# A change to a kernel

A Trainium2 kernel in raw Bass. Each change is traced through the code before it is run; then its result is given, and at the end why.

## The inputs

From the reference program:

~~~python
D_MODEL = 1024
BATCH = 1
SEQ = 256
DEPTH = 2
GRID_W = 64
CTX_LEN = 256
N_EVEN = (DEPTH + 1) // 2
N_ODD = DEPTH // 2
N_MOD = 6
FNET_GROUPS = 4
FNET_GROUP_DIM = 128
FNET_WIDTH = FNET_GROUPS * FNET_GROUP_DIM
NA_HEADS = 8
NA_HEAD_DIM = 64
NA_WIDTH = NA_HEADS * NA_HEAD_DIM
NA_KH_MAX = 8
NA_KW = 16
EVEN_IN_WIDTH = FNET_WIDTH + 3 * NA_WIDTH
EVEN_MIX_WIDTH = FNET_WIDTH + NA_WIDTH
GQA_Q_HEADS = 12
GQA_KV_HEADS = 3
GQA_HEAD_DIM = 64
GQA_Q_WIDTH = GQA_Q_HEADS * GQA_HEAD_DIM
GQA_KV_WIDTH = GQA_KV_HEADS * GQA_HEAD_DIM
Q_BLOCK = 128
ROPE_THETA = 10000.0
S5_GROUPS = 16
S5_GROUP_DIM = 16
S5_WIDTH = S5_GROUPS * S5_GROUP_DIM
S5_STATE = 64
S5_DT_MIN = 0.001
S5_DT_MAX = 0.1
ODD_IN_WIDTH = GQA_Q_WIDTH + 2 * GQA_KV_WIDTH + S5_WIDTH
ODD_MIX_WIDTH = GQA_Q_WIDTH + S5_WIDTH
D_FF_DENSE = 2816
N_EXPERTS = 8
TOP_K = 2
D_FF_EXPERT = 3584
EPS = 1e-6
NEG_INF = -1e30
kernel_name = 'hybrid_fourier_natten_gqa_s5_moe_dit'
~~~

The reference program's inputs, by name, type and shape:

~~~text
x: float32 [1, 256, 1024]
c: float32 [1, 1024]
ctx: float32 [1, 256, 1024]
c_ctx: float32 [1024]
ev_mod_w: float32 [1, 1024, 6144]
ev_mod_b: float32 [1, 6144]
ev_norm_mix: float32 [1, 1024]
ev_norm_ffn: float32 [1, 1024]
ev_w_in: float32 [1, 1024, 2048]
ev_q_gain: float32 [1, 64]
ev_k_gain: float32 [1, 64]
ev_rpb: float32 [1, 8, 15, 31]
ev_w_out: float32 [1, 1024, 1024]
ev_ffn_w1: float32 [1, 1024, 2816]
ev_ffn_w3: float32 [1, 1024, 2816]
ev_ffn_w2: float32 [1, 2816, 1024]
od_mod_w: float32 [1, 1024, 6144]
od_mod_b: float32 [1, 6144]
od_norm_mix: float32 [1, 1024]
od_norm_ffn: float32 [1, 1024]
od_w_in: float32 [1, 1024, 1408]
od_q_gain: float32 [1, 64]
od_k_gain: float32 [1, 64]
od_s5_a_re: float32 [1, 2, 16, 64]
od_s5_a_im: float32 [1, 2, 16, 64]
od_s5_log_step: float32 [1, 2, 16]
od_s5_b_re: float32 [1, 2, 16, 64, 16]
od_s5_b_im: float32 [1, 2, 16, 64, 16]
od_s5_c_re: float32 [1, 2, 16, 16, 64]
od_s5_c_im: float32 [1, 2, 16, 16, 64]
od_s5_d: float32 [1, 256]
od_s5_glu_w: float32 [1, 256, 256]
od_s5_glu_b: float32 [1, 256]
od_w_out: float32 [1, 1024, 1024]
od_router_w: float32 [1, 1024, 8]
od_router_b: float32 [1, 8]
od_exp_w1: float32 [1, 8, 1024, 3584]
od_exp_w3: float32 [1, 8, 1024, 3584]
od_exp_w2: float32 [1, 8, 3584, 1024]
~~~

## The kernel

This version passes the check below. Parts that the changes do not touch are left out, as marked.

~~~python
from contextlib import ExitStack
import numpy as np
import concourse.bass as bass
from concourse import mybir
F32 = mybir.dt.float32
F32R = mybir.dt.float32r
I32 = mybir.dt.int32
ALU = mybir.AluOpType
ACT = mybir.ActivationFunctionType
AX = mybir.AxisListType.X
P = 128
D = 1024
DC = D // P
SEQ = CTX = 256
GRID_W = 64
LAT_TILES, TILES = SEQ // P, (SEQ + CTX) // P
TOK = SEQ + CTX
HD = 64
NA_HEADS, NA_KW, NA_DR = 8, 16, 15
ROWS = SEQ // GRID_W
QH, KVH = 12, 3
S5_GROUPS, S5_DIM, S5_STATE = 16, 16, 64
PAIRS = S5_GROUPS // 2
UNITS = 2 * PAIRS
FF = 2816
FC = FF // P
NE, FE = 8, 3584
EC = FE // P
EPS = 1e-6
# ... lines 30 to 35 stand in the diff
S_OUT_O = S_IN_O + 4
S_MOE = S_OUT_O + 2
W13_SLOTS, W2_SLOTS = EC // 2, EC // 4
GATHER_AT = 8
E_UNITS = 2 * (W13_SLOTS + W2_SLOTS)
AHEAD = 3
F_UNITS = 2 * (UP_SLOTS + DOWN_SLOTS)
PASSES = ((0, 0), (0, 1), (1, 0))
RES_FFN = 8 * len(FG)
C_ID, C_REV, C_TRI, C_ONE, C_IOTA, C_MASK, C_COS, C_SIN = 0, 128, 256, 384, 512, 640, 704, 832
C_ALL = 960
V_COND, V_NORM, V_MODB, V_ARE, V_AIM, V_STEP, V_D, V_GLUB = 0, 16, 48, 144, 160, 176, 192, 194
V_HEAD, V_RB, V_RW, V_ALL = 196, 452, 460, 524
H_EQ, H_EK, H_OQ, H_OK = range(4)
M_SH1, M_SC1, M_G1, M_SH2, M_SC2, M_G2 = range(0, 48, 8)
S_R, S_PW = 21, 22
ROUND = 12582912.0
LN2_PARTS = (0.693359375, float(np.log(2) - 0.693359375))
TURN_PARTS = (6.28125, 0.0019340515136718750, float(2 * np.pi - 6.28125 - 0.0019340515136718750))
def constants():
    c = np.zeros((P, C_ALL), np.float32)
    i = np.arange(P)
# ... lines 58 to 62 left out
    q, k = (i % GRID_W)[:, None], np.arange(GRID_W)[None, :]
    start = np.clip(q - NA_KW // 2, 0, GRID_W - NA_KW)
    c[:, C_MASK:C_MASK + GRID_W] = np.where((k >= start) & (k < start + NA_KW), 0.0, -1e30)
    freq = 10000.0 ** (-np.arange(HD // 4, dtype=np.float32) / np.float32(HD // 4))
    for t in range(LAT_TILES):
        tok = t * P + i
        ang = np.concatenate([(tok // GRID_W)[:, None].astype(np.float32) * freq,
                              (tok % GRID_W)[:, None].astype(np.float32) * freq], 1).astype(np.float32)
        cos, sin = np.cos(ang), np.sin(ang)
        c[:, C_COS + t * HD:C_COS + (t + 1) * HD] = np.repeat(cos, 2, 1)
        c[:, C_SIN + t * HD:C_SIN + (t + 1) * HD] = np.stack([-sin, sin], 2).reshape(P, HD)
    return c
def dft_constants():
    n = np.arange(SEQ)
    ang = 2 * np.pi * ((n[:, None] * n[None, :]) % SEQ) / SEQ
    tok = np.concatenate([np.cos(ang), np.sin(ang)], 1).reshape(2, P, 2 * SEQ).transpose(1, 0, 2)
    n = np.arange(P)
    ang = 2 * np.pi * ((n[:, None] * n[None, :]) % P) / P
    ch = np.concatenate([np.cos(ang), -np.sin(ang)], 1) / np.sqrt(SEQ * P)
    return np.concatenate([tok.reshape(P, 4 * SEQ), ch], 1).astype(np.float32)
def build(nc, a, out):
    ctx = ExitStack()
    with ctx:
        def sb(name, shape, dt=F32):
            return ctx.enter_context(nc.sbuf_tensor(name, shape, dt))
        def sem(name):
            return ctx.enter_context(nc.semaphore(name))
        bank = [ctx.enter_context(nc.psum_tensor(f"bank{i}", [P, 512], F32)) for i in range(8)]
        with nc.sbuf_tensor("ring", [P, HALVES, HALF], F32) as ring:
            pass
        with nc.sbuf_tensor("rest", [P, HALVES, HALF], F32R) as rest:
            pass
        sb("held_ring", [P, HALVES, HALF])
        with nc.sbuf_tensor("rows", [P, 6 * D], F32) as rows:
            pass
        WR = sb("WR", [P, HALVES, HALF], F32R)
        X = sb("X", [P, TILES, D])
        with ExitStack() as mixing:
            def mix(name, shape, dt=F32):
                return mixing.enter_context(nc.sbuf_tensor(name, shape, dt))
            S = mix("S", [P, 6656])
            HT = mix("HT", [P, 4096])
            B = mix("B", [P, FC * TOK])
        with ExitStack() as dense:
            def ffn(name, shape, dt=F32):
                return dense.enter_context(nc.sbuf_tensor(name, shape, dt))
            GF = ffn("GF", [P, 2, D])
# ... lines 110 to 112 left out
            with nc.sbuf_tensor("gTr", [P, 2, max(FG), TOK], F32R) as gTr:
                pass
            xnf = ffn("xnf", [P, TILES, D])
        with ExitStack() as moe:
            def exp(name, shape, dt=F32):
                return moe.enter_context(nc.sbuf_tensor(name, shape, dt))
# ... lines 119 to 137 left out
        hT = HT[:, :].rearrange("p (c t) -> p c t", c=DC)
        xn = B[:, 0:TILES * D].rearrange("p (t d) -> p t d", t=TILES)
        hn = B[:, 0:4 * TOK * 4].rearrange("p (n t c) -> p n t c", n=4, t=TILES)
        oT = B[:, 2048:2048 + DC * TOK].rearrange("p (c t) -> p c t", c=DC)
        G = S[:, 0:2 * D].rearrange("p (s d) -> p s d", s=2)
# ... lines 143 to 171 left out
        lo = [S[:, 1024 + 256 * i:1280 + 256 * i].rearrange("p (u n) -> p u n", u=UNITS) for i in range(2)]
# ... lines 173 to 181 left out
        pick = B[:, 2048:4352].rearrange("p (t e s) -> p t e s", t=2, e=NE + 1)
        gTall = B[:, 4352:6400].rearrange("p (e t) -> p e t", e=NE)
        gpick = B[:, 6400:8448].rearrange("p (t e s) -> p t e s", t=2, e=NE)
# ... lines 185 to 188 left out
        half_landed = [sem(f"half{i}_landed") for i in range(HALVES)]
# ... lines 190 to 216 left out
        y5_ready, y5_gelu, glu_landed, glu_psum, glu_sig, ssm_ready = (
            sem("y5_ready"), sem("y5_gelu"), sem("glu_landed"), sem("glu_psum"), sem("glu_sig"), sem("ssm_ready"))
        logits, top_gap, top_exp, sel_ready, ranks, flag_ready = (
            sem("logits"), sem("top_gap"), sem("top_exp"), sem("sel_ready"), sem("ranks"), sem("flag_ready"))
        pick_ready, gpick_turned, gta_act, gta_dve = (
            sem("pick_ready"), sem("gpick_turned"), sem("gta_act"), sem("gta_dve"))
        e_gather, xf_act, xf_dve, xe_hi, xe_lo, e_silu, e_gated, e_turned, heT_hi, heT_lo = (
            sem("e_gather"), sem("xf_act"), sem("xf_dve"), sem("xe_hi"), sem("xe_lo"), sem("e_silu"),
            sem("e_gated"), sem("e_turned"), sem("heT_hi"), sem("heT_lo"))
        y_act, y_dve, e_scatter, e_added, gte_ready = (
            sem("y_act"), sem("y_dve"), sem("e_scatter"), sem("e_added"), sem("gte_ready"))
        final_ready, halves_reused = sem("final_ready"), sem("halves_reused")
        out_done = sem("out_done")
        block = ctx.enter_context(nc.Block())
        def part(i, h, n=HALF):
            return (WR if i == 0 else rest)[:, h % HALVES, 0:n]
        def slot(i):
# ... lines 234 to 240 stand in the diff
                F_SLOTS.append(("up", n))
                F_ORDER += [("up", n, m) for m in range(2)]
            for d in range(2):
                F_SLOTS.append(("down", q, d))
                F_ORDER += [("down", q, d, kh) for kh in range(2)]
        def read(i):
            if i < S_IN_E:
                return mod_psum, i + 1
            if i < S_MOD[1]:
                return in_psum, 4 * (i - S_IN_E + 1)
            if i < S_OUT_E:
                return mod_psum, 12 + i - S_MOD[1] + 1
            if i < S_FFN:
                return res_psum, 4 * (i - S_OUT_E + 1)
            if i < S_IN_O:
                return unit_done, 2 * (i - S_FFN + 1)
# ... lines 257 to 263 stand in the diff
            what = F_ORDER[g]
            return HALF if what[0] == "up" else FG[what[1]] // 2 * 512
        MOD_FILL = []
        for n in range(12):
            cuts = (0, 4, 8) if n < 4 else (0, 3, 6, 8)
            MOD_FILL += [(n, range(x, y)) for x, y in zip(cuts, cuts[1:])]
        NORMS = [(0, M_SH1, M_SC1, 4, 0), (0, M_SH2, M_SC2, 4, 8),
                 (1, M_SH1, M_SC1, 4, 8 + RES_FFN), (1, M_SH2, M_SC2, 2, 12 + RES_FFN)]
        def XN(q):
            return xnf if q == 1 else xn
        GATES = [(0, M_G1, 2), (0, M_G2, 2), (1, M_G1, 1), (1, M_G2, 1)]
        qT, kT = hT[:, 0:4], hT[:, 4:8]
        def even_jobs():
            jobs = []
            for h in range(NA_HEADS):
                rows = slice(64 * (h % 2), 64 * (h % 2) + HD)
                for t in range(2):
                    jobs.append((qT[rows, h // 2, t * P:(t + 1) * P], kT[rows, h // 2, :], TOK,
                                 [hn[:, 3, k, h * HD:(h + 1) * HD] for k in range(4)], h % 2, h, 0))
            for h in range(NA_HEADS):
                rows = slice(64 * (h % 2), 64 * (h % 2) + HD)
                for t in range(2, 4):
                    jobs.append((qT[rows, h // 2, t * P:(t + 1) * P], kT[rows, h // 2, SEQ:], CTX,
                                 [hn[:, 3, 2 + k, h * HD:(h + 1) * HD] for k in range(2)], h % 2, h, 1))
            return jobs
        EVEN_JOBS = even_jobs()
        ODD_JOBS = [(qTo[64 * (h % 2):64 * (h % 2) + HD, h // 2, t * P:(t + 1) * P],
                     kTo[64 * (h % 2):64 * (h % 2) + HD, h // 4, :], TOK,
                     [vn[:, k, (h // 4) * HD:(h // 4 + 1) * HD] for k in range(4)], h % 2, h, 0)
                    for h in range(QH) for t in range(2)]
# ... lines 294 to 351 stand in the diff
                        sp.wait_ge(*read(S_MOE - RING + u // 2))
                    expert_half(0, NE * rnd, u, rnd > 0)
                with sp.Fori(0, NE - 1) as e:
                    for u in range(HALVES, E_UNITS):
                        expert_half(e, e + NE * rnd, u, True)
                    for u in range(HALVES):
                        expert_half(e + 1, e + 1 + NE * rnd, u, True)
                for u in range(HALVES, E_UNITS):
                    expert_half(NE - 1, NE - 1 + NE * rnd, u, True)
            expert_weights(0)
            sp.wait_ge(flag_ready, 1)
            crowded = sp.value_load(flag[0:1, 0:1], min_val=0, max_val=1)
            with sp.If(crowded > 0):
                expert_weights(1)
            for t in range(LAT_TILES):
                sp.wait_ge(final_ready, 2 * (t + 1))
                sp.dma_start(out[0, t * P:(t + 1) * P, :], X[:, t, :]).then_inc(out_done, 16)
            sp.wait_ge(out_done, 16 * LAT_TILES)
        @block.tensor
        def _(pe):
            def modulation():
                pe.wait_ge(cond_ready, 1)
                pe.wait_ge(cst_landed, 16)
                for n in range(13):
                    if n < 12:
# ... lines 377 to 379 left out
                        w = slot(n).rearrange("p (k n) -> p k n", k=DC)
# ... lines 381 to 392 left out
            def modulation_part(n, chunks):
                if chunks[0] == 0:
                    if n == 0:
                        pe.wait_ge(four_o, 8)
                    wait_slot(pe, S_MOD[1] + n)
                    pe.wait_ge(mod_row, 12 + n)
                w = slot(S_MOD[1] + n).rearrange("p (k n) -> p k n", k=DC)
# ... lines 400 to 408 left out
            def norm_turn(q):
                tiles = NORMS[q][3]
                pe.wait_ge(xn_ready, sum(NORMS[i][3] for i in range(q + 1)))
# ... lines 412 to 423 left out
            def w_in_even():
                wait_ht(0)
                for j in range(16):
                    n, t = divmod(j, 4)
                    if t == 0:
                        wait_slot(pe, S_IN_E + n)
# ... lines 430 to 434 left out
                    w = slot(S_IN_E + n).rearrange("p (k n) -> p k n", k=DC)
                    for c in range(DC):
                        mm = pe.matmul(bank[4 + j % 4][:, :], hT[:, c, t * P:(t + 1) * P], w[:, c, :],
                                       start=(c == 0), stop=(c == DC - 1))
                    mm.then_inc(in_psum, 1)
            def qk_turn_even():
                for j in range(8):
                    n, c = divmod(j, 4)
# ... lines 443 to 450 left out
            def fourier():
# ... lines 452 to 454 left out
                for u in range(9):
                    if u < 8:
                        s, g = divmod(u, 4)
# ... lines 458 to 504 left out
            def gate_rows(q):
                layer, m, streams = GATES[q]
                k = 2 * sum(GATES[i][2] for i in range(q))
# ... lines 508 to 520 left out
            def w_out(slot0, tiles, oTv, r0):
                for half in range(2):
                    wait_slot(pe, slot0 + half)
                    w = slot(slot0 + half).rearrange("p (k n) -> p k n", k=DC)
                    for t in range(tiles):
                        r = r0 + half * tiles + t
# ... lines 527 to 532 left out
            def dense_swiglu(r0):
                for u, what in enumerate(F_ORDER):
                    pe.wait_ge(split_lo, u + 1)
                    if what[0] == "up":
                        n, m = what[1:]
                        w = [part(i, 2 * S_FFN + u).rearrange("p (k n) -> p k n", k=DC) for i in range(2)]
# ... lines 539 to 542 left out
                        if u and F_ORDER[u - 1][0] == "down":
                            q = F_ORDER[u - 1][1]
                            pe.wait_ge(res_gated, r0 + 8 * (q + 1))
                        for f in range(2):
                            for c in range(DC):
                                if u == 0 and f == 0:
                                    pe.wait_ge(ht_lo, c + 1)
                                for x, (i, j) in enumerate(PASSES):
# ... lines 551 to 553 left out
                    else:
                        q, d, kh = what[1:]
                        k0, ks = sum(FG[:q]), FG[q] // 2
                        w = [part(i, 2 * S_FFN + u, ks * 512).rearrange("p (k n) -> p k n", k=ks) for i in range(2)]
                        if kh == 0:
                            if d == 0 and q:
                                pe.wait_ge(res_gated, r0 + 8 * q - 4)
                            if d == 1:
                                pe.wait_ge(g_full, k0 + FG[q])
                        for k in range(ks):
                            c = ks * kh + k
                            if d == 0:
                                pe.wait_ge(g_lo, k0 + c + 1)
                            for t in range(TILES):
                                for x, (i, j) in enumerate(PASSES):
                                    mm = pe.matmul(bank[t + (4 if d == 0 else 0)][:, :],
                                                   gTr[:, i, c, t * P:(t + 1) * P], w[j][:, k, :],
                                                   start=(c == 0 and x == 0), stop=(c == FG[q] - 1 and x == 2))
# ... lines 572 to 576 left out
            fourier()
            pe.wait_ge(qk_act, 4)
            pe.wait_ge(qk_dve, 4)
            attention(EVEN_JOBS, 0)
            modulation_turn()
            gate_rows(0)
            pe.wait_ge(o_ready, len(EVEN_JOBS) // 2)
            pe.wait_ge(four_o, 8)
            w_out(S_OUT_E, 4, oT, 0)
            norm_turn(1)
            gate_rows(1)
            dense_swiglu(8)
            def w_in_odd():
                wait_ht(2)
                for i, (n, t) in enumerate(IN_JOBS):
                    if t == 0:
                        wait_slot(pe, S_IN_O + n)
                    if i >= 4:
                        pe.wait_ge(*((in_normed, i + 5) if i - 4 < 8 else (in_copied, i + 1)))
                    w_ = IN_COLS[n][1]
                    w = slot(S_IN_O + n)[:, 0:DC * w_].rearrange("p (k n) -> p k n", k=DC)
                    for c in range(DC):
                        mm = pe.matmul(bank[4 + i % 4][:, 0:w_], hT[:, c, t * P:(t + 1) * P], w[:, c, :],
                                       start=(c == 0), stop=(c == DC - 1))
                    mm.then_inc(in_psum, 1)
            def turn_odd():
                for jj in range(10):
                    j = 8 + jj
                    if jj == 0:
                        pe.wait_ge(head_ready, 12)
                    if jj == 3:
                        pe.wait_ge(head_ready, 16)
                    if jj == 6:
                        pe.wait_ge(in_copied, 16)
                    pe.wait_ge(qk_act if j % 2 == 0 else qk_dve, j // 2)
                    for t in range(4):
                        o = bank[j % 2][:, t * P:(t + 1) * P]
                        if jj < 3:
                            mm = pe.transpose(o, qn[:, t % 2, (2 * jj + t // 2) * P:(2 * jj + t // 2 + 1) * P], ident)
                        elif jj < 6:
                            mm = pe.transpose(o, kn[:, t, jj - 3, :, :].rearrange("p b d -> p (b d)"), ident)
                        elif jj < 8:
                            mm = pe.transpose(o, un[:, (t + 2) % 4, (jj - 6) * P:(jj - 5) * P], ident)
# ... lines 620 to 623 left out
            def s5():
# ... lines 625 to 636 left out
                for k in range(UNITS + 1):
                    if k < UNITS:
                        j, d = divmod(k, 2)
# ... lines 640 to 646 left out
                    if k >= 1:
                        j, d = divmod(k - 1, 2)
                        r, u = 32 * (j % 4), PAIRS * d + j
                        pe.wait_ge(s5_s, k)
                        for i, c in enumerate((C5[0], C5neg, C5[1], C5[1])):
# ... lines 652 to 670 left out
            w_out(S_OUT_O, 2, oTo, 8 + RES_FFN)
# ... lines 672 to 674 left out
            for t in range(2):
                for c in range(DC):
                    mm = pe.matmul(bank[2][:, 8 * t:8 * t + 8], hT[:, c, t * P:(t + 1) * P],
# ... lines 678 to 682 left out
            for o, parts in ((0, [(tri, 0)]), (8, [(one, 0), (tri, 1)]), (16, [(one, 0), (one, 1)])):
                for k, (m, t) in enumerate(parts):
                    mm = pe.matmul(bank[3][:, o:o + 8], m, sel[:, 8 * t:8 * t + 8], start=(k == 0),
                                   stop=(k == len(parts) - 1))
            mm.then_inc(ranks, 1)
            def gather(e, n):
                pe.wait_ge(e_added, 4 * n + 1)
                for h in range(2):
                    for j in range(4):
                        c = 4 * h + j
                        for t in range(2):
                            mm = pe.matmul(bank[6 + h][:, j * P:(j + 1) * P], xn[:, t, c * P:(c + 1) * P],
                                           pick[:, t, bass.ds(e, 1), :].rearrange("p o s -> p (o s)"),
                                           start=(t == 0), stop=(t == 1))
                    mm.then_inc(e_gather, 1)
            def turn_hidden(n, m):
                pe.wait_ge(e_gated, 2 + W13_SLOTS * n + m + 1)
                pe.wait_ge(heT_lo, W13_SLOTS * n + m + 1)
# ... lines 701 to 703 left out
            def expert(e, rnd):
                n = e + NE * rnd
                g = F_UNITS + E_UNITS * n
                pe.wait_ge(xe_lo, n + 1 + rnd)
                for u in range(E_UNITS):
                    pe.wait_ge(split_lo, g + u + 1)
                    w = [part(i, 2 * S_MOE + u) for i in range(2)]
                    if u < 2 * W13_SLOTS:
                        m, kh = divmod(u, 2)
                        if kh == 0:
                            pe.wait_ge(e_gated, W13_SLOTS * n + m + 1)
                        for k in range(4):
                            for x, (i, j) in enumerate(PASSES):
# ... lines 717 to 723 left out
                    else:
                        v = u - 2 * W13_SLOTS
                        pe.wait_ge(heT_lo, 2 + W13_SLOTS * n + v + 1)
                        for k in range(2):
                            c = 2 * v + k
                            for h in range(2):
                                for x, (i, j) in enumerate(PASSES):
                                    mm = pe.matmul(bank[4 + h][:, :], heTr[:, i, c, :],
                                                   w[j][:, D * k + 512 * h:D * k + 512 * h + 512],
                                                   start=(c == 0 and x == 0), stop=(c == EC - 1 and x == 2))
                        mm.then_inc(unit_done, 1)
                        if v == 0:
                            turn_hidden(n, W13_SLOTS - 1)
# ... lines 737 to 741 left out
                for k in range(4):
                    h, t = divmod(k, 2)
# ... lines 744 to 749 left out
            def experts(rnd):
# ... lines 751 to 753 left out
                gather(0, NE * rnd)
# ... lines 755 to 763 left out
                with pe.Fori(0, NE) as e:
                    expert(e, rnd)
            experts(0)
            pe.wait_ge(flag_ready, 1)
            crowded = pe.value_load(flag[0:1, 0:1], min_val=0, max_val=1)
            with pe.If(crowded > 0):
                experts(1)
        @block.scalar
        def _(act):
# ... lines 773 to 775 left out
            act.dma_start(X[:, 2:4, :], a["ctx"][0].rearrange("(t p) d -> p t d", p=P)).then_inc(x_landed, 16)
# ... lines 777 to 795 left out
            def modulate(q):
                layer, sh, sc = NORMS[q][0:3]
                act.wait_ge(coef_ready, q + 1)
                for c in range(0, DC, 2):
# ... lines 800 to 802 left out
                    dst = hf[:, c % 4, :] if q == 1 else hT[:, c, :]
                    for s in range(NORMS[q][3] // 2):
                        ins = act.activation(dst[:, s * SEQ:(s + 1) * SEQ], bank[c % 4][:, s * SEQ:(s + 1) * SEQ],
# ... lines 806 to 813 left out
            for j in range(16):
                n, t = divmod(j, 4)
# ... lines 816 to 823 left out
            for j in range(0, 8, 2):
                act.wait_ge(qk_turned, j + 1)
                act.activation(hT[:, j, :], bank[0][:, :], ACT.Copy).then_inc(qk_act, 1)
# ... lines 827 to 849 left out
                        act.activation(pT[:, (k // 2) % 2, 0:keys // P, (k % 2) * P:(k % 2 + 1) * P],
                                       bank[3 + k % 2][:, 0:keys].rearrange("p (k q) -> p k q", q=P),
                                       ACT.Copy).then_inc(pt_ready, 1)
            def gate_rows(q):
                layer, m, streams = GATES[q]
                k = 2 * sum(GATES[i][2] for i in range(q))
                if q:
                    act.wait_ge(res_gated, [0, 8, 8 + RES_FFN, 12 + RES_FFN][q])
                if q % 2 == 0:
                    act.wait_ge(prob_turned, len(EVEN_JOBS) + (len(ODD_JOBS) if q else 0))
                for s in range(streams):
                    for half in range(2):
                        act.wait_ge(gate_psum, k + 1)
                        g = (G[:, s, :], GF[:, s, :], G[:, s, :], G2)[q]
                        act.activation(g[:, half * 512:(half + 1) * 512], bank[7][:, :],
                                       ACT.Copy).then_inc(gate_ready, 1)
                        k += 1
# ... lines 867 to 873 stand in the diff
                act.activation(part(0, h, n), ring[:, h % HALVES, 0:n], ACT.Copy).then_inc(split_hi, 1)
            act.wait_ge(mod_turned, 2)
            for g in range(2):
                split(g, 2 * S_FFN + g)
            squares(1)
            modulate(1)
            gate_rows(1)
            for g in range(2, AHEAD):
                split(g, 2 * S_FFN + g)
            for u, what in enumerate(F_ORDER):
                if u + AHEAD < F_UNITS:
                    split(u + AHEAD, 2 * S_FFN + u + AHEAD)
                if what[0] == "down":
                    continue
                n, m = what[1:]
                if m == 0:
# ... lines 890 to 894 left out
                else:
                    for f in range(2):
                        act.wait_ge(g_full, 2 * n + f + 1)
                        act.activation(gTr[:, 0, (2 * n + f) % max(FG), :], gf[:, f, :], ACT.Copy).then_inc(g_hi, 1)
# ... lines 899 to 904 left out
            for i, (n, t) in enumerate(IN_JOBS):
# ... lines 906 to 910 left out
                w_ = (512, 256, 192)[n]
# ... lines 912 to 915 left out
                act.activation(sqo[:, i % 2, 0:w_], ps[:, 0:w_], ACT.Square).then_inc(in_squared, 1)
                if n == 2:
                    act.activation(vn[:, t, :], ps[:, 192:384], ACT.Copy).then_inc(in_copied, 1)
                root(hss[:, 0:w_ // HD])
            for j in range(8, 18, 2):
                act.wait_ge(qk_turned, j + 1)
                jj = j - 8
                dst = (HT[:, 512 * jj:512 * jj + 512] if jj < 6 else uT[(jj - 6) // 2][:, jj % 2, :])
                act.activation(dst, bank[0][:, :], ACT.Copy).then_inc(qk_act, 1)
            act.dma_start(gluw, a["od_s5_glu_w"][0].rearrange("(k p) n -> p k n", p=P)).then_inc(glu_landed, 16)
            act.wait_ge(s5_turned, 1)
            act.activation(BT[0], bank[2][:, :], ACT.Copy).then_inc(s5_bt_act, 1)
            act.wait_ge(y5_ready, 1)
            act.activation(y5s[:, :, :], y5[:, :, :], ACT.Gelu_apprx_tanh).then_inc(y5_gelu, 1)
            act.wait_ge(glu_psum, 1)
            for m in range(2):
                ins = act.activation(y5[:, m, :], bank[6][:, m * SEQ:(m + 1) * SEQ], ACT.Sigmoid,
                                     bias=vec[:, V_GLUB + m:V_GLUB + m + 1])
# ... lines 934 to 940 stand in the diff
            gate_rows(2)
            split_unit(0, 0)
            split_unit(0, 1)
            squares(3)
            modulate(3)
            gate_rows(3)
            for u in range(2, AHEAD + 1):
                split_unit(0, u)
            act.wait_ge(top_gap, 1)
            act.activation(s5v[:, R_T, 4:6], s5v[:, R_T, 2:4], ACT.Exp).then_inc(top_exp, 1)
            def tasks(n, u, rnd):
                g = F_UNITS + E_UNITS * n
                if u < 2 * W13_SLOTS and u % 2 == 1:
                    m = u // 2
                    act.wait_ge(unit_done, g + u + 1)
                    act.activation(sile[:, m % 2, :], bank[m % 2][:, 0:256], ACT.Silu).then_inc(e_silu, 1)
                    if m >= 1:
                        turned(n, m - 1)
                if u == 2 * W13_SLOTS:
                    turned(n, W13_SLOTS - 1)
                if u == 2 * W13_SLOTS + GATHER_AT:
                    gathered(n + rnd + 1)
                if u == E_UNITS - 1:
                    act.wait_ge(unit_done, g + E_UNITS)
# ... lines 965 to 974 left out
            def turned(n, m):
                act.wait_ge(e_turned, W13_SLOTS * n + m + 1)
                act.activation(heTr[:, 0, 2 * m:2 * m + 2, :], bank[2 + m % 2][:, 0:2 * P]
                               .rearrange("p (c s) -> p c s", c=2), ACT.Copy).then_inc(heT_hi, 1)
            def expert(n, rnd, last):
                for u in range(1, E_UNITS):
                    if u + AHEAD < E_UNITS:
                        split_unit(n, u + AHEAD)
                    elif not last:
                        split_unit(n + 1, u + AHEAD - E_UNITS)
# ... lines 985 to 987 left out
            def experts(rnd):
# ... lines 989 to 992 left out
                gathered((NE + 1) * rnd)
                for u in range(AHEAD + 1) if rnd else ():
                    split_unit(NE * rnd, u)
                with act.Fori(0, NE - 1) as e:
                    expert(e + NE * rnd, rnd, False)
                expert(NE - 1 + NE * rnd, rnd, True)
            experts(0)
            act.wait_ge(flag_ready, 1)
            crowded = act.value_load(flag[0:1, 0:1], min_val=0, max_val=1)
            with act.If(crowded > 0):
                experts(1)
        @block.vector
        def _(dve):
# ... lines 1006 to 1033 left out
            def normed(q):
                tiles = NORMS[q][3]
                dve.wait_ge(square_sum, sum(NORMS[i][3] for i in range(q + 1)))
                rsqrt_mean(rstd[:, 0:tiles], ss[:, 0:tiles], D)
# ... lines 1038 to 1040 left out
            def modulate(q):
                layer, sh = NORMS[q][0:2]
                for c in range(1, DC, 2):
# ... lines 1044 to 1046 left out
                    dst = hf[:, c % 4, :] if q == 1 else hT[:, c, :]
                    for s in range(NORMS[q][3] // 2):
                        ins = dve.tensor_scalar(dst[:, s * SEQ:(s + 1) * SEQ], bank[c % 4][:, s * SEQ:(s + 1) * SEQ],
# ... lines 1050 to 1056 left out
            def gated_sum(half_tiles, r0, banks, buf, gate, wait):
                dve.wait_ge(gate_ready, wait)
                for k, (half, t) in enumerate(half_tiles):
                    r = r0 + k
# ... lines 1061 to 1081 left out
            for j in range(4, 12):
                n, t = divmod(j, 4)
# ... lines 1084 to 1092 left out
            for j in range(1, 8, 2):
                dve.wait_ge(qk_turned, j + 1)
                dve.tensor_copy(hT[:, j, :], bank[1][:, :]).then_inc(qk_dve, 1)
            for u in range(8):
                s, g = divmod(u, 4)
# ... lines 1098 to 1137 left out
            def split(g):
                h, n = 2 * S_FFN + g, unit_width(g)
                dve.wait_ge(split_hi, g + 1)
                dve.tensor_tensor(part(1, h, n), ring[:, h % HALVES, 0:n], part(0, h, n).bitcast(F32),
# ... lines 1142 to 1151 left out
            for u, what in enumerate(F_ORDER):
                if u + AHEAD < F_UNITS:
                    split(u + AHEAD)
                if what[0] == "up" and what[2] == 1:
                    n = what[1]
# ... lines 1157 to 1162 left out
                    for f in range(2):
                        c = (2 * n + f) % max(FG)
# ... lines 1165 to 1167 left out
                if what[0] == "down" and what[3] == 1:
                    q, d = what[1:3]
# ... lines 1170 to 1176 left out
            for i, (n, t) in enumerate(IN_JOBS[:8]):
                heads = (8, 4, 3)[n]
                w_ = heads * HD
                dve.wait_ge(in_squared, 8 + i + 1)
                dve.tensor_reduce(hss[:, 0:heads], sqo[:, i % 2, 0:w_].rearrange("p (h d) -> p h d", d=HD), AX,
# ... lines 1182 to 1184 left out
                dst = (kn[:, t, :, 0, :] if n == 2 else
                       qn[:, t, 512 * n:512 * n + w_].rearrange("p (h d) -> p h d", d=HD))
                dve.tensor_tensor(dst, bank[4 + i % 4][:, 0:w_].rearrange("p (h d) -> p h d", d=HD),
# ... lines 1188 to 1190 left out
            for j in range(9, 18, 2):
                dve.wait_ge(qk_turned, j + 1)
                jj = j - 8
                dst = (HT[:, 512 * jj:512 * jj + 512] if jj < 6 else uT[(jj - 6) // 2][:, jj % 2, :])
                dve.tensor_copy(dst, bank[1][:, :]).then_inc(qk_dve, 1)
# ... lines 1196 to 1198 left out
            for k in range(UNITS):
                j, d = divmod(k, 2)
# ... lines 1201 to 1234 left out
            def split_unit(n, u):
                h = 2 * S_MOE + u
                dve.wait_ge(split_hi, F_UNITS + E_UNITS * n + u + 1)
                dve.tensor_tensor(part(1, h), ring[:, h % HALVES, :], part(0, h).bitcast(F32),
# ... lines 1239 to 1249 left out
            def wide(x):
                return x.unsqueeze(2).to_broadcast([P, 2, NE])
            top = s5v[:, R_T, :]
            dve.memset(acc[:, :, :], 0.0)
            dve.memset(pick[:, :, NE, :], 0.0)
# ... lines 1255 to 1257 left out
            step(dve.tensor_tensor(R(R_L), bank[2][:, 0:16].rearrange("p (t e) -> p t e", t=2),
                                   vec[:, V_RB:V_RB + 8].unsqueeze(1).to_broadcast([P, 2, NE]), ALU.add))
            step(dve.tensor_scalar(R(R_C), cst[:, C_IOTA:C_IOTA + 8].unsqueeze(1).to_broadcast([P, 2, NE]),
                                   -1.0, float(NE), ALU.mult, ALU.add))
            for k, (src, hot) in enumerate(((R_L, R_O1), (R_L2, R_O2))):
                step(dve.tensor_reduce(top[:, 8 + 2 * k:10 + 2 * k], R(src), AX, ALU.max))
                step(dve.tensor_tensor(R(R_EQ), R(src), wide(top[:, 8 + 2 * k:10 + 2 * k]), ALU.is_equal))
# ... lines 1265 to 1285 left out
            def tasks(n, u, rnd):
                g = F_UNITS + E_UNITS * n
                if u < 2 * W13_SLOTS and u % 2 == 1:
                    m = u // 2
                    dve.wait_ge(e_silu, W13_SLOTS * n + m + 1)
# ... lines 1291 to 1294 left out
                if u == 2 * W13_SLOTS:
                    turned(n, W13_SLOTS - 1)
                if u == 2 * W13_SLOTS + GATHER_AT:
                    gathered(n + rnd + 1)
                if u == E_UNITS - 1:
                    dve.wait_ge(unit_done, g + E_UNITS)
                    dve.tensor_copy(ye[:, 512:1024], bank[5][:, :]).then_inc(y_dve, 1)
            def turned(n, m):
                dve.wait_ge(heT_hi, W13_SLOTS * n + m + 1)
# ... lines 1304 to 1315 left out
            def scattered(n):
                for k in range(4):
                    h, t = divmod(k, 2)
# ... lines 1319 to 1321 left out
            def expert(n, rnd, last):
                for u in range(1, E_UNITS):
                    if u + AHEAD < E_UNITS:
                        split_unit(n, u + AHEAD)
                    elif not last:
                        split_unit(n + 1, u + AHEAD - E_UNITS)
# ... lines 1328 to 1331 left out
            def experts(rnd):
                iota, rank = cst[:, C_IOTA:C_IOTA + P], (R_POS, R_POS2)[rnd]
                for table, times in ((pick, R_SEL), (gpick, R_GATE)):
                    for e in range(NE):
# ... lines 1336 to 1344 left out
                gathered((NE + 1) * rnd)
                for u in range(AHEAD + 1) if rnd else ():
                    split_unit(NE * rnd, u)
                with dve.Fori(0, NE - 1) as e:
                    expert(e + NE * rnd, rnd, False)
                expert(NE - 1 + NE * rnd, rnd, True)
# ... lines 1351 to 1353 left out
            experts(0)
            crowded = dve.value_load(flag[0:1, 0:1], min_val=0, max_val=1)
            with dve.If(crowded > 0):
                experts(1)
# ... lines 1358 to 1364 left out
        def _(pool):
# ... lines 1366 to 1370 left out
            def residual(half_tiles, r0, buf):
                for k, (half, t) in enumerate(half_tiles):
                    r = r0 + k
# ... lines 1374 to 1388 left out
            step(pool.tensor_scalar(V(4), V(3), float(1 / np.log(2)), ROUND, ALU.mult, ALU.add))
            step(pool.tensor_scalar(V(4), V(4), -ROUND, None, ALU.add))
            for part in LN2_PARTS:
                step(pool.tensor_scalar(V(5), V(4), -part, None, ALU.mult))
# ... lines 1393 to 1406 left out
            step(pool.tensor_scalar(K_, V(6), 1.0 / (2 * np.pi), ROUND, ALU.mult, ALU.add))
            step(pool.tensor_scalar(K_, K_, -ROUND, None, ALU.add))
            for part in TURN_PARTS:
                step(pool.tensor_scalar(V(20), K_, -part, None, ALU.mult))
# ... lines 1411 to 1418 left out
            for _ in range(8):
# ... lines 1420 to 1434 left out
            for j in range(8):
                n, t = divmod(j, 4)
# ... lines 1437 to 1441 left out
            def load_bias(h):
                for t in range(2):
                    for q in range(2):
                        row = 2 * t + q
                        src = bass.AP(a["rpb"].tensor, (h * NA_DR + 7 - row) * RPB_PAD,
                                      [[1, GRID_W], [RPB_PAD, ROWS], [1, GRID_W]])
                        pool.dma_start(bias_raw[64 * q:64 * q + 64, h % 2, t * SEQ:(t + 1) * SEQ]
                                       .rearrange("p (r c) -> p r c", r=ROWS), src).then_inc(bias_landed[h % 2], 16)
# ... lines 1450 to 1464 left out
            for q in range(len(FG)):
# ... lines 1466 to 1468 left out
            for i, (x, y, op) in enumerate(((0, 1, ALU.subtract), (1, 0, ALU.add))):
# ... lines 1470 to 1479 left out
            for tab in (lo, hi):
                for i in range(2):
                    step(pool.memset(tab[i][:, :, 0:1], 1.0 - i))
            for k in range(9):
                row = S_PW
                tab, m = (lo, 1 << k) if k < 4 else (hi, 1 << (k - 4))
# ... lines 1486 to 1489 left out
            for i, (n, t) in enumerate(IN_JOBS[:8]):
# ... lines 1491 to 1511 left out
            for k in range(UNITS):
                j, d = divmod(k, 2)
                u = PAIRS * d + j
                h = [x[:, u, :].unsqueeze(2).to_broadcast([P, 32, 16]) for x in hi]
                l = [x[:, u, :].unsqueeze(1).to_broadcast([P, 32, 16]) for x in lo]
# ... lines 1517 to 1528 left out
            def experts(rnd):
                pool.wait_ge(gta_act, 2 * (rnd + 1))
                pool.wait_ge(gta_dve, 2 * (rnd + 1))
                with pool.Fori(0, NE) as e:
                    n = e + NE * rnd
                    pool.wait_ge(e_gather, 2 * (n + rnd) + 4)
                    pool.tensor_copy(gTe[:, :], gTall[:, bass.ds(e, 1), :]
                                     .rearrange("p o t -> p (o t)")).then_inc(gte_ready, 1)
            experts(0)
            pool.wait_ge(flag_ready, 1)
            crowded = pool.value_load(flag[0:1, 0:1], min_val=0, max_val=1)
            with pool.If(crowded > 0):
                experts(1)
_OUTS = [((1, SEQ, D), "float32")]
def host_layout(inp):
    f = {k: np.ascontiguousarray(np.asarray(v)) for k, v in inp.items()}
    v = np.zeros((P, V_ALL), np.float32)
    def cols(x):
        return x.reshape(-1, P).T
    v[:, V_COND:V_COND + 16] = np.stack([cols(f["c"][0]), cols(f["c_ctx"])], 2).reshape(P, 16)
    for q, n in enumerate(("ev_norm_mix", "ev_norm_ffn", "od_norm_mix", "od_norm_ffn")):
        v[:, V_NORM + 8 * q:V_NORM + 8 * q + 8] = cols(f[n][0])
    for q, n in enumerate(("ev_mod_b", "od_mod_b")):
        v[:, V_MODB + 48 * q:V_MODB + 48 * q + 48] = cols(f[n][0])
    def states(x):
        return x.reshape(2, PAIRS, 2 * S5_STATE).transpose(2, 0, 1).reshape(P, UNITS)
    v[:, V_ARE:V_ARE + 16] = states(f["od_s5_a_re"][0])
    v[:, V_AIM:V_AIM + 16] = states(f["od_s5_a_im"][0])
    v[:, V_STEP:V_STEP + 16] = states(np.repeat(f["od_s5_log_step"][0][:, :, None], S5_STATE, 2))
    v[:, V_D:V_D + 2] = cols(f["od_s5_d"][0])
    v[:, V_GLUB:V_GLUB + 2] = cols(f["od_s5_glu_b"][0])
    for q, n in enumerate(("ev_q_gain", "ev_k_gain", "od_q_gain", "od_k_gain")):
        v[:, V_HEAD + HD * q:V_HEAD + HD * (q + 1)] = f[n][0][None, :]
    v[:, V_RW:V_RW + 64] = f["od_router_w"][0].reshape(DC, P, NE).transpose(1, 0, 2).reshape(P, 64)
    v[:, V_RB:V_RB + 8] = f["od_router_b"][0][None, :]
    rpb = np.zeros((NA_HEADS, NA_DR, RPB_PAD), np.float32)
    rpb[:, :, 63 - (NA_KW - 1):63 + NA_KW] = f["ev_rpb"][0][:, :, ::-1]
    bb = np.zeros((2, 2, S5_STATE, UNITS, 2, S5_DIM), np.float32)
    cc = np.zeros((2, 2, S5_STATE, UNITS, 2, S5_DIM), np.float32)
    for part, s in enumerate(("re", "im")):
        for g in range(2):
            bb[part, g, :, :, g, :] = (f[f"od_s5_b_{s}"][0].reshape(2, PAIRS, 2, S5_STATE, S5_DIM)[:, :, g]
                                       .transpose(2, 0, 1, 3).reshape(S5_STATE, UNITS, S5_DIM))
            cc[part, g, :, :, g, :] = (f[f"od_s5_c_{s}"][0].reshape(2, PAIRS, 2, S5_DIM, S5_STATE)[:, :, g]
# ... lines 1573 to 1580 stand in the diff
    import concourse.bacc as bacc
    from concourse.bass_utils import run_bass_kernel_spmd
    nc = bacc.Bacc("TRN2", target_bir_lowering=False, num_devices=1)
    arrays = host_layout(inputs)
    a = {n: nc.dram_tensor(f"in_{n}", x.shape, mybir.dt.from_np(x.dtype), kind="ExternalInput").ap()
         for n, x in arrays.items()}
    out = nc.dram_tensor("out_0", _OUTS[0][0], F32, kind="ExternalOutput").ap()
    build(nc, a, out)
    r = run_bass_kernel_spmd(nc, [{f"in_{n}": x for n, x in arrays.items()}], core_ids=[0])
    return r.results[0]["out_0"]
~~~

## The check

Each version is built for the chip and then run in the instruction-level simulator with its race detector on. The run must end, and the outputs must be finite and agree with the reference within bounds. A version can fail by a data race, a semaphore race, a deadlock, NaN or inf, wrong values, a read of memory that it has not written, or a refusal by the build. The simulator fills memory that was never written with NaN and refuses most reads of bytes that still belong to an earlier tile.

## Change 1, to the kernel above

~~~diff
--- before.py
+++ after.py
@@ -30,6 +30,7 @@
 RPB_PAD = 127
 RING, HALVES, HALF = 3, 6, 2048
 FG = [6, 6, 6, 4]
+IN_COLS = [(0, 512), (512, 256), (768, 384), (1152, 256)]
 UP_SLOTS, DOWN_SLOTS = FC // 2, 2 * len(FG)
 S_MOD, S_IN_E, S_OUT_E, S_FFN = [0, 16], 12, 28, 30
 S_IN_O = S_FFN + UP_SLOTS + DOWN_SLOTS
@@ -234,7 +235,7 @@
             return ring[:, 2 * (i % RING):2 * (i % RING) + 2, :].rearrange("p h n -> p (h n)")
         def wait_slot(eng, i):
             for h in (2 * i, 2 * i + 1):
-                eng.wait_ge(half_landed[h % HALVES], 32 * (h // HALVES + 1))
+                eng.wait_ge(half_landed[h % HALVES], 16 * (h // HALVES + 1))
         F_ORDER, F_SLOTS = [], []
         for q, ks in enumerate(FG):
             for n in range(sum(FG[:q]) // 2, sum(FG[:q + 1]) // 2):
@@ -257,7 +258,6 @@
             if i < S_OUT_O:
                 return in_psum, 16 + [2, 4, 8, 12][i - S_IN_O]
             return res_psum, 8 + 2 * (i - S_OUT_O + 1)
-        IN_COLS = [(0, 512), (512, 256), (768, 384), (1152, 256)]
         IN_JOBS = [(n, t) for n in range(4) for t in range(LAT_TILES if n < 2 else TILES)]
         ATTN_E = 4 * NA_HEADS
         def unit_width(g):
@@ -294,58 +294,36 @@
         (R_L, R_EQ, R_L2, R_C, R_O1, R_O2, R_SEL, R_GATE, R_POS, R_POS2, R_T) = range(11)
         @block.sync
         def _(sp):
-            def load(i, parts):
+            def load(i, w, n=HALF):
                 if i >= RING:
                     sp.wait_ge(*read(i - RING))
-                for k, (dst, src) in enumerate(parts):
-                    sp.dma_start(dst, src).then_inc(half_landed[(2 * i + k // 2) % HALVES], 16)
-            def columns(i, w, lo, n):
-                dst = slot(i)[:, 0:DC * n].rearrange("p (k n) -> p k n", k=DC)
-                src = w.rearrange("(k p) n -> p k n", p=P)[:, :, lo:lo + n]
-                load(i, [(dst[:, k:k + 2], src[:, k:k + 2]) for k in range(0, DC, 2)])
-            def up_slot(i, n):
-                dst = slot(i).rearrange("p (m k n) -> p m k n", m=2, k=DC)
-                src = [a[w][0].rearrange("(k p) n -> p k n", p=P) for w in ("ev_ffn_w1", "ev_ffn_w3")]
-                load(i, [(dst[:, m, k:k + 4], src[m][:, k:k + 4, 256 * n:256 * n + 256])
-                         for m in range(2) for k in (0, 4)])
-            def down_slot(i, q, d):
-                k0, ks = sum(FG[:q]), FG[q] // 2
-                dst = ring[:, 2 * (i % RING):2 * (i % RING) + 2, 0:ks * 512].rearrange("p h (k n) -> p h k n", k=ks)
-                src = a["ev_ffn_w2"][0].rearrange("(k p) n -> p k n", p=P)[:, :, 512 * d:512 * d + 512]
-                load(i, [(dst[:, h, k:e], src[:, k0 + ks * h + k:k0 + ks * h + e])
-                         for h in range(2) for k, e in ((0, 1), (1, ks))])
+                for h in range(2):
+                    sp.dma_start(ring[:, (2 * i + h) % HALVES, 0:n],
+                                 w[h, :, 0:n]).then_inc(half_landed[(2 * i + h) % HALVES], 16)
             for n in range(12):
-                columns(S_MOD[0] + n, a["ev_mod_w"][0], 512 * n, 512)
+                load(S_MOD[0] + n, a["ev_mod"][n])
             for n in range(4):
-                columns(S_IN_E + n, a["ev_w_in"][0], 512 * n, 512)
+                load(S_IN_E + n, a["ev_in"][n])
             for n in range(12):
-                columns(S_MOD[1] + n, a["od_mod_w"][0], 512 * n, 512)
+                load(S_MOD[1] + n, a["od_mod"][n])
             for n in range(2):
-                columns(S_OUT_E + n, a["ev_w_out"][0], 512 * n, 512)
+                load(S_OUT_E + n, a["ev_out"][n])
             for j, what in enumerate(F_SLOTS):
-                (up_slot if what[0] == "up" else down_slot)(S_FFN + j, *what[1:])
-            for n, (lo_, w_) in enumerate(IN_COLS):
-                columns(S_IN_O + n, a["od_w_in"][0], lo_, w_)
+                if what[0] == "up":
+                    load(S_FFN + j, a["ffn_up"][what[1]])
+                else:
+                    load(S_FFN + j, a["ffn_down"][2 * what[1] + what[2]], FG[what[1]] // 2 * 512)
+            for n, (_, w_) in enumerate(IN_COLS):
+                load(S_IN_O + n, a["od_in"][n], w_ * DC // 2)
             for n in range(2):
-                columns(S_OUT_O + n, a["od_w_out"][0], 512 * n, 512)
+                load(S_OUT_O + n, a["od_out"][n])
             def expert_half(e, n, u, wait):
                 h = (2 * S_MOE + u) % HALVES
                 if wait:
                     sp.wait_ge(unit_done, F_UNITS + E_UNITS * n + u - HALVES + 1)
                     sp.sem_inc(halves_reused, 1)
-                if u < 2 * W13_SLOTS:
-                    m, k = divmod(u, 2)
-                    dst = ring[:, h, :].rearrange("p (k m n) -> p k m n", k=4, m=2)
-                    for i, w in enumerate((a["od_exp_w1"], a["od_exp_w3"])):
-                        sp.dma_start(dst[:, :, i, :],
-                                     w[0, bass.ds(e, 1), 512 * k:512 * k + 512, 256 * m:256 * m + 256]
-                                     .rearrange("o (k p) n -> p (o k) n", p=P)).then_inc(half_landed[h], 16)
-                else:
-                    r0 = 2 * P * (u - 2 * W13_SLOTS)
-                    for i in range(2):
-                        sp.dma_start(ring[:, h, i * D:(i + 1) * D],
-                                     a["od_exp_w2"][0, bass.ds(e, 1), r0 + i * P:r0 + (i + 1) * P, :]
-                                     .rearrange("o p n -> p (o n)")).then_inc(half_landed[h], 16)
+                sp.dma_start(ring[:, h, :], a["experts"][bass.ds(e, 1), u]
+                             .rearrange("o p n -> p (o n)")).then_inc(half_landed[h], 16)
             def expert_weights(rnd):
                 for u in range(HALVES):
                     if rnd == 0:
@@ -867,7 +845,7 @@
             attention(EVEN_JOBS, 0)
             gate_rows(0)
             def split(g, h):
-                act.wait_ge(half_landed[h % HALVES], 32 * (h // HALVES + 1))
+                act.wait_ge(half_landed[h % HALVES], 16 * (h // HALVES + 1))
                 if g >= HALVES:
                     act.wait_ge(unit_done, g - HALVES + 1)
                 n = unit_width(g)
@@ -934,7 +912,7 @@
             ins.then_inc(glu_sig, 1)
             def split_unit(n, u):
                 h = 2 * S_MOE + u
-                act.wait_ge(half_landed[h % HALVES], 32 * (h // HALVES + 1) + n * (32 * E_UNITS // HALVES))
+                act.wait_ge(half_landed[h % HALVES], 16 * (h // HALVES + 1) + n * (16 * E_UNITS // HALVES))
                 act.wait_ge(unit_done, F_UNITS + E_UNITS * n + u - HALVES + 1)
                 act.activation(part(0, h), ring[:, h % HALVES, :], ACT.Copy).then_inc(split_hi, 1)
             attention(ODD_JOBS, ATTN_E)
@@ -1573,8 +1551,29 @@
                                        .transpose(3, 0, 1, 2).reshape(S5_STATE, UNITS, S5_DIM))
     arrays = {"vec": v, "cst": constants(), "dft": dft_constants(), "rpb": rpb,
               "s5b": bb.reshape(2, P, UNITS * 32), "s5c": cc.reshape(2, P, UNITS * 32)}
-    for n in ("x", "ctx", "ev_mod_w", "ev_w_in", "ev_w_out", "ev_ffn_w1", "ev_ffn_w3", "ev_ffn_w2", "od_mod_w",
-              "od_w_in", "od_s5_glu_w", "od_w_out", "od_router_w", "od_exp_w1", "od_exp_w3", "od_exp_w2"):
+    def slots(w, cols):
+        x = np.zeros((len(cols), 2, P, HALF), np.float32)
+        for i, (at, n) in enumerate(cols):
+            x[i, :, :, :n * DC // 2] = (w[:, at:at + n].reshape(2, DC // 2, P, n).transpose(0, 2, 1, 3)
+                                        .reshape(2, P, n * DC // 2))
+        return x
+    def strips(w):
+        return slots(w, [(at, 512) for at in range(0, w.shape[1], 512)])
+    arrays.update(ev_mod=strips(f["ev_mod_w"][0]), ev_in=strips(f["ev_w_in"][0]), od_mod=strips(f["od_mod_w"][0]),
+                  ev_out=strips(f["ev_w_out"][0]), od_out=strips(f["od_w_out"][0]),
+                  od_in=slots(f["od_w_in"][0], IN_COLS))
+    up = np.stack([f["ev_ffn_w1"][0], f["ev_ffn_w3"][0]])
+    arrays["ffn_up"] = (up.reshape(2, DC, P, UP_SLOTS, 256).transpose(3, 0, 2, 1, 4).reshape(UP_SLOTS, 2, P, HALF))
+    down = np.zeros((DOWN_SLOTS, 2, P, HALF), np.float32)
+    for q, ks in enumerate(FG):
+        part = f["ev_ffn_w2"][0][P * sum(FG[:q]):P * sum(FG[:q + 1])].reshape(2, ks // 2, P, 2, 512)
+        down[2 * q:2 * q + 2, :, :, :ks // 2 * 512] = part.transpose(3, 0, 2, 1, 4).reshape(2, 2, P, ks // 2 * 512)
+    arrays["ffn_down"] = down
+    w13 = np.stack([f["od_exp_w1"][0], f["od_exp_w3"][0]], 1).reshape(NE, 2, 2, 4, P, W13_SLOTS, 256)
+    w13 = w13.transpose(0, 5, 2, 4, 3, 1, 6).reshape(NE, 2 * W13_SLOTS, P, HALF)
+    w2 = f["od_exp_w2"][0].reshape(NE, 2 * W2_SLOTS, 2, P, D).transpose(0, 1, 3, 2, 4).reshape(NE, 2 * W2_SLOTS, P, HALF)
+    arrays["experts"] = np.concatenate([w13, w2], 1)
+    for n in ("x", "ctx", "od_s5_glu_w"):
         arrays[n] = f[n]
     return arrays
 def kernel(**inputs):
~~~

### Trace

1. The diff, hunk by hunk.
- IN_COLS moves from inside `build` to module level with the same four pairs: (0,512), (512,256), (768,384), (1152,256).
- `wait_slot`: the step of `half_landed[0..5]` falls from 32 to 16 per pass.
- Sync block: `load` now issues one DMA per half, `ring[:, (2*i+h)%HALVES, 0:n]` from `w[h, :, 0:n]`, +16. `columns`, `up_slot` and `down_slot` go. The sources become ev_mod, ev_in, od_mod, ev_out, ffn_up, ffn_down, od_in and od_out. `expert_half` issues one DMA from `a["experts"]`.
- `split` and `split_unit` on ScalarE: thresholds of 16 instead of 32.
- `host_layout`: builds the packed arrays and keeps only x, ctx and od_s5_glu_w unpacked.

2. Constants. UP_SLOTS = 22//2 = 11 and DOWN_SLOTS = 8, so S_IN_O = 30+19 = 49, S_OUT_O = 53, S_MOE = 55. W13_SLOTS = 14, W2_SLOTS = 7, E_UNITS = 42.

3. Do the semaphore counts fit? Slot i fills halves 2i and 2i+1 modulo 6, each with one DMA. Slot 0: half 0 gets 16, and the wait is 16*(0+1) = 16. Slot 50: h = 100, 100//6+1 = 17, wait 272; half 4 was filled by h = 4, 10, ..., 100, which is 17 fills of 16, or 272. Slot 54: h = 108, 19 fills of half 0, 304. These agree.

4. Experts: h = 110+u. For u = 0, half 2 has had h = 2, ..., 110, 19 fills, and the wait is 16*19 + n*(16*42//6) = 304+112n. One expert fills each half 7 times, 7*16 = 112. For n = 7, u = 41: h = 151, half 1, 16*26+784 = 1200; before the experts half 1 had 19 fills (h = 1, ..., 109: 304), then 8*7 = 56 more, 75*16 = 1200. Closed.

5. Can two DMAs in flight on one half semaphore fill one count? The Trainium skill's DMA page warns that partial increments of two such DMAs can meet one wait. A reload is issued only after `sp.wait_ge(*read(i - RING))`, or after the `unit_done` wait with `u - HALVES + 1`, and a consumer reaches that count only after waiting for the previous full 16. There is now one DMA per fill instead of two, so no overlap is added.

6. Layout of 512-column slots. Host: `w[:, at:at+n].reshape(2, DC // 2, P, n).transpose(0, 2, 1, 3)` gives [h, p, k, n]. Half 0 holds chunks 0 to 3 at 0:2048, half 1 holds chunks 4 to 7. The flat view `slot(i)` puts chunk 4 at 2048, which is where `"p (k n) -> p k n"` with k = 8, n = 512 looks. Modulation, even input and both output projections match.

7. ffn_up. Host axes (i, k, p, slot, n) transposed (3,0,2,1,4) give slot, i, p, k, n. The reader takes unit m as `part(i, 2*S_FFN+u)` with "p (k n)", k = 8, 256 columns: half m holds w1 or w3. It matches.

8. ffn_down. Host (h, k, p, d, n) becomes d, h, p, k, n at index 2q+d. Load width for q = 0 is 3*512 = 1536, for q = 3 it is 2*512 = 1024. Its consumers read each half separately: `part(i, 2 * S_FFN + u, ks * 512)` and `ring[:, h % HALVES, 0:n]` with n from `unit_width`. Both are half-based, so short halves are harmless here.

9. Experts. w13 axes (e, i, kh, k, p, m, n) transposed (0,5,2,4,3,1,6) give e, m, kh, p, k, i, n. Unit 2m+kh holds (k, i, n), the old "p (k m n)" order. w2: 3584 = 14*2*128 rows become e, v, p, i, n, and the reader takes `w[j][:, D * k + 512 * h:...]` with k as i. 28+14 = 42 units. The operand `a["experts"][bass.ds(e, 1), u]` is [1, 128, 2048], regrouped to [128, 2048], the shape of the destination. e+1 in the loop reaches 7 at most. Closed.

10. od_in has slots narrower than 512. Does its reader use the half-based layout too? The load is `load(S_IN_O + n, a["od_in"][n], w_ * DC // 2)`. For n = 1, w_ = 256, width 1024: half 4 of the ring receives chunks 0 to 3 at 0:1024, and half 5 receives chunks 4 to 7 at 0:1024, which is 2048:3072 of the flat slot. The reader is unchanged: `w = slot(S_IN_O + n)[:, 0:DC * w_].rearrange("p (k n) -> p k n", k=DC)`. It takes flat 0:2048, with chunk c at 256c. Chunks 0 to 3 are right. Chunks 4 to 7 are taken at 1024:2048 of half 4, which this load does not write. The removed `columns` wrote `slot(i)[:, 0:DC * n]` contiguously, so the old pair agreed and the new one does not.

11. The other od_in slots.
- n = 0, w_ = 512: the halves are full, correct.
- n = 2, w_ = 384, width 1536: the reader puts chunk 4 at 1536:1920 of half 0 (unwritten by this load), chunk 5 at 1920:2304 (straddling), chunk 6 at 2304:2688, chunk 7 at 2688:3072. The real chunk 4 begins at 2048. All four are wrong.
- n = 3, w_ = 256: as for n = 1, in halves 2 and 3.

12. What lies in the gaps: NaN or never-written memory?
- Slot 50 shares half 4 with slots 47, 44 and 41. Slot 47 is F_SLOTS[17], down(3,0), which wrote 0:1024. Slot 44, down(2,1), wrote 0:1536. Slot 41 is an up slot, full. So 1024:1536 holds old w2 weights and 1536:2048 old up weights.
- Slot 51 shares half 0 with slots 48 (0:1024) and 45 (up, full), so 1536:2048 holds up weights.
- Slot 52 shares half 2 with slot 49, od_in 0, full, so 1024:2048 holds its chunks 2 and 3.

All of it was written and is finite.

13. Is any of these stale reads a race? Their writers were awaited by `split` long before, or for slot 49 by `wait_slot`. The dense units pass through `split_lo` to TensorE. The next writer of half 4 is slot 53, which waits for `in_psum` at 16+4, and that is incremented by the last matmul of the slot 50 jobs. Slot 51's reads of half 1 at 0:1024 come after `wait_slot` has waited for both halves. No unordered pair follows.

14. Names. `a["od_s5_glu_w"]` and `a["ctx"]` remain in the arrays. `V_RW` supplies the router from `vec`. UP_SLOTS, DOWN_SLOTS and IN_COLS are module globals, so `host_layout` resolves them. No printed line still reads a removed array.

15. Effect on the result. Query heads 8 to 11, all odd keys and values, and the S5 input are each summed with half of the 1024 input channels multiplied by unrelated weights. These feed `w_out(S_OUT_O, ...)`, the residual, the router and the experts. The normalisations keep values moderate, so no printed line turns them into inf. The error is of the size of the projections themselves, not of rounding.

16. Weighing. Counts, ordering and the other packed layouts close. The one fault is the od_in packing against the contiguous reader of `w_in_odd`. It is certain on every schedule, silent to the race detector, and gives finite data. The forecast is finite outputs that disagree with the reference.

Verdict before the run: it gives wrong values (chance of passing: 3 in 100).

### Result

The version read memory that it had not written, or went out of bounds.

~~~text
RuntimeError: Attempt to read data for sbuf tensor ring (id: 6) accessed memory that's potentially conflicting with
  - rest (line 94, 
~~~

## Trying a fix

Step 10 found it: `w_in_odd` reads chunk 4 of slot 50 from the gap in `ring`. The in-place split last wrote those bytes through `rest`, the alias in the message, hence a refused read, not step 12's finite data. The reader must take each half separately.

~~~diff
--- before.py
+++ after.py
@@ -573,7 +573,8 @@
                         pe.wait_ge(*((in_normed, i + 5) if i - 4 < 8 else (in_copied, i + 1)))
                     w_ = IN_COLS[n][1]
-                    w = slot(S_IN_O + n)[:, 0:DC * w_].rearrange("p (k n) -> p k n", k=DC)
+                    w = [ring[:, (2 * (S_IN_O + n) + h) % HALVES, 0:w_ * DC // 2]
+                         .rearrange("p (k n) -> p k n", k=DC // 2) for h in range(2)]
                     for c in range(DC):
-                        mm = pe.matmul(bank[4 + i % 4][:, 0:w_], hT[:, c, t * P:(t + 1) * P], w[:, c, :],
+                        mm = pe.matmul(bank[4 + i % 4][:, 0:w_], hT[:, c, t * P:(t + 1) * P], w[c // 4][:, c % 4, :],
                                        start=(c == 0), stop=(c == DC - 1))
                     mm.then_inc(in_psum, 1)
~~~

Chunks 0 to 3 now come from the first half and 4 to 7 from the second, over exactly the widths 2048, 1024, 1536 and 1024 that `load` writes, so no gap is read. `wait_slot` already awaits both halves, and no semaphore count or allocation changes. The remaining risk is an expert-packing fault hidden behind this stop; steps 4 and 9 recount cleanly, so a pass is likely. Chance of passing: 91 in 100.

The patched version passed the check.

The pass confirms that reading each half at its loaded width closes the refused read, and no second fault showed; the patched version was not run on a chip. It cures the fault and gives up nothing of the packed, one-DMA-per-half loads. The other place to mend was the load side: `od_in` packed flat across both halves and loaded at the full width `HALF`, since the narrow width would still leave the gap, would also have agreed with the old reader, untried.

## Why change 1 failed

The deciding rule is the check's own: it refuses most reads of bytes that still belong to another tile, this matmul's among them. Before the change `columns` filled `slot(i)[:, 0:DC * n]` contiguously, so every byte that `w_in_odd` read had just been loaded under the name it was read by. By the code's layout, a chip would multiply by residuals or other weights and give wrong projections (not run).

The trace in hindsight. Steps 10 and 11 found the faulty lines and the right offsets; step 12 misjudged what lay there. It said 1024:1536 "holds old w2 weights" and 1536:2048 up weights, taking `ring` as the last writer. Its "All of it was written and is finite" is true of the bytes, so the words "not step 12's finite data" above go too far: the check refuses them because they were last written as `rest`, not because they are not finite. `part` returns `(WR if i == 0 else rest)`, and the declarations free `ring` before `rest` is placed, with `held_ring` reserving that one span. So the gap of slot 50 held residuals of slot 44, down(2,1), and of slot 41 under another name. The same applies to 1536:2048 of half 0 for slot 51, left by slot 45. Only slot 52's gap, filled by slot 49, was last written as `ring`.

Step 13 took over the wrong writers: it tested the order of the DMA writers, while the last writer of the slot 50 and 51 gaps was VectorE's `split`. Its finding of no unordered pair is not contradicted, because TensorE had waited for `split_lo` in the dense units. Step 16 rested on the finite data of step 12 and chose wrong values, although the refused read is met first. The patched version bears out its finding that the other layouts and counts close.

To carry over. When a packed load leaves gaps that a reader still covers, find the last writer of those bytes and the tensor name it used, including tensors whose closed `with` blocks share one span, before choosing between wrong values and a refused read.
